# A change to a kernel

A Trainium2 kernel in raw Bass. Each change is traced through the code before it is run; then its result is given, and at the end why.

## The inputs

From the reference program:

~~~python
D_MODEL = 1024
BATCH = 1
SEQ = 256
DEPTH = 2
CHUNK = 64
Q_BLOCK = 128
PLE_DIM = 256
MLA_HEADS = 4
MLA_NOPE = 64
MLA_ROPE = 32
MLA_V = 64
MLA_Q_RANK = 192
MLA_KV_RANK = 128
ROPE_THETA = 10000.0
DIFF_HEADS = 4
DIFF_QK = 64
DIFF_V = 2 * DIFF_QK
SB_HEADS = 4
SB_D = 64
REL_BUCKETS = 32
REL_MAX_DIST = 128
N_EXPERTS = 16
N_GROUPS = 4
EXPERTS_PER_GROUP = N_EXPERTS // N_GROUPS
TOP_K = 2
D_EXPERT = 512
MLA_IN = MLA_Q_RANK + MLA_KV_RANK + MLA_ROPE
DIFF_IN = 2 * DIFF_HEADS * 2 * DIFF_QK + DIFF_HEADS * DIFF_V
SB_IN = 3 * SB_HEADS * SB_D
D_IN = MLA_IN + DIFF_IN + SB_IN
D_MIX = MLA_HEADS * MLA_V + DIFF_HEADS * DIFF_V + SB_HEADS * SB_D
DEEPNORM_ALPHA = (2 * DEPTH) ** 0.25
DEEPNORM_BETA = (8 * DEPTH) ** -0.25
EPS = 1e-5
NEG_INF = -1e30
GLA_HEADS = 4
GLA_DK = 128
GLA_DV = 128
GLA_QK = GLA_HEADS * GLA_DK
GLA_V = GLA_HEADS * GLA_DV
GLA_GATE_RANK = 16
GLA_GATE_NORM = 16.0
GLA_CHUNK = 64
GMLP_GROUPS = 4
GMLP_GROUP_CH = 128
GMLP_CHUNK = 128
MOBA_HEADS = 4
def setup_inputs(seed=0):
    out = dict(first_inputs(seed))
    for name, value in second_inputs(seed + 1).items():
        if name != "x":
            out[name + "_2"] = value
    return out
def setup_inputs(seed=0):
    import zlib
    import numpy as np
    out = dict(_drawn_inputs(seed))
    spreads = {}
    factors = {'mla_q_norm': 8.0,
     'mla_kv_norm': 4.767,
     'w_gate_up_2': 2.763,
     'b_gate_2': 7.772,
     'gla_norm_w_2': 27.333,
     'gmlp_ln_g_2': 51.629,
     'gmlp_ln_b_2': 48.596,
     'gmlp_b_s_2': 2.992}
    for name, (base, spread) in spreads.items():
        noise = np.random.default_rng([zlib.crc32(name.encode()), seed]).standard_normal(out[name].shape)
        drawn = base * np.exp(spread * noise) if base else spread * noise
        out[name] = __import__('jax').numpy.asarray(drawn.astype(out[name].dtype))
    for name, factor in factors.items():
        out[name] = (out[name] * factor).astype(out[name].dtype)
    return out
~~~

## The kernel

This version passes the check below. Parts that the changes do not touch are left out, as marked.

~~~python
from contextlib import ExitStack
import numpy as np
import concourse.mybir as mybir
F32 = mybir.dt.float32
F32R = mybir.dt.float32r
I32 = mybir.dt.int32
ALU = mybir.AluOpType
ACT = mybir.ActivationFunctionType
AX = mybir.AxisListType
P = 128
SLOTS = P // 2
GROUP = 4
S = 256
NT = S // P
D = 1024
KD = D // P
DEPTH = 2
ALPHA = float((2 * DEPTH) ** 0.25)
# ... lines 19 to 33 left out
C_IDENT, C_TRI, C_ONES, C_SBKEEP, C_SBNEG, C_CAUSAL, C_CHUNK, C_SCAN, C_COL, C_RANK, C_SWAP, C_IOTA, C_FOLD = (
# ... lines 35 to 141 left out
class Signals:
# ... lines 143 to 151 left out
    def mark(self, name, *label, by=1):
        self.count[name] = self.count.get(name, 0) + by
        if label:
            self.value[name, label] = self.count[name]
        return self.sem(name), by
    def landing(self, name, *label):
        return self.mark(name, *label, by=16)
    def also(self, name, *label):
        self.value[name, label] = self.count[name]
    def at(self, name, *label):
        return self.sem(name), self.value[name, label] if self.counted else 1
    def now(self, name):
        return self.sem(name), self.count.get(name, 0)
class Banks:
# ... lines 166 to 171 left out
        for sig, old in sorted({f for b in banks for f in self.former[b]}):
# ... lines 173 to 177 left out
    def take(self, pe, label, by, n=1, among=8):
        b = self.turn % among
        if b + n > among:
            b = 0
        self.turn = b + n
        return self.hold(pe, label, list(range(b, b + n)), by)
    def wait_free(self, pe, bank):
        for sig, label in sorted({f for f in self.former[bank] if f}):
            pe.wait_ge(*self.signals.at(sig, label))
    def of(self, label):
        return self.first.get(label, 0)
# ... lines 189 to 196 left out
def build(nc, a, out):
    with ExitStack() as ctx:
        def sb(name, shape, dt=F32):
            return ctx.enter_context(nc.sbuf_tensor(name, shape, dt))
        sig = Signals(lambda name: ctx.enter_context(nc.semaphore(name)))
        banks = Banks(sig)
# ... lines 203 to 210 left out
        hT = (sb("hT_hi", [P, KD, S], F32R), sb("hT_lo", [P, KD, S], F32R))
# ... lines 212 to 219 left out
        y_e = (sb("expert_rows_hi", [P, 2, 512], F32R), sb("expert_rows_lo", [P, 2, 512], F32R))
# ... lines 221 to 229 left out
        PS = ctx.enter_context(nc.psum_tensor("PS", [P, 8, 512], F32))
        ident = const[:, C_IDENT:C_IDENT + P]
        tri, ones = const[:, C_TRI:C_TRI + P], const[:, C_ONES:C_ONES + P]
        before = const[:, C_SBKEEP:C_SBKEEP + P]
        fold = const[:, C_FOLD:C_FOLD + SLOTS]
        chunk_mask = const[0:64, C_CHUNK:C_CHUNK + 64]
        swap32 = const[0:32, C_SWAP:C_SWAP + 32]
# ... lines 237 to 243 left out
        def two_banks(b, n=4):
            return PS[:, b:b + 2, :].rearrange("p b n -> p (b n)").rearrange("p (h s) -> p h s", h=n)
# ... lines 246 to 333 left out
        def transpose(pe, o, i):
            n = i.shape[0]
            return pe.transpose(o, i, const[0:n, C_IDENT:C_IDENT + n])
        def project_T(pe, names, x, by, KC=KD, among=8, between=None, norm=None):
            for name in names:
                u = use(pe, name)
                b = banks.take(pe, name, by, among=among)
                for j in range(u.n // P):
                    if j and between is not None:
                        take_steps(between, 2)
                    for k in range(KC):
                        if norm and j == 0 and k % 4 == 0:
                            pe.wait_ge(*sig.at("dve_took", f"{norm} T1{k // 4}"))
# ... lines 347 to 349 left out
        def project_T_wide(pe, names, x, by, KC=KD, among=8):
            for name in names:
                u = use(pe, name)
                for c in range(2):
                    b = banks.take(pe, f"{name} c{c}", by, among=among)
# ... lines 355 to 361 left out
        def project_rows(pe, label, names, n, x, by, among=8, at=None, between=None, norm=None):
            if norm:
                keep_clock(pe, banks.turn % among, 8)
                turn_tile(pe, norm, 0)
            b = [banks.hold(pe, f"{label} t{t}", (at[t],), by) if at else banks.take(pe, f"{label} t{t}", by, among=among)
                 for t in range(NT)]
            k0 = 0
            for name in names:
                if k0 and between is not None:
                    between()
                u = use(pe, name)
                if norm:
                    keep_clock(pe, banks.turn % among, 4)
                for t in range(NT):
                    if norm and t:
                        turn_tile(pe, norm, 1)
                    for k in range(u.k):
                        kk = k0 + k
                        if norm and kk % 4 == 0:
                            pe.wait_ge(*sig.at("dve_took", f"{norm} T{t}{kk // 4}"))
                        last = rows_still(pe, PS[:, b[t], 0:n], u, at_k(x, kk, t * P, (t + 1) * P), at_k(u.pair, k, 0, n),
                                          kk == 0, kk == KD - 1, t == k == 0)
                    if t == 0 and name == names[-1]:
                        last.then_inc(*sig.mark("ps", f"{label} t0"))
                last.then_inc(*sig.mark("ps", name))
                k0 += u.k
            sig.also("ps", f"{label} t1")
        def accumulate_rows(pe, names, x, k_of, label, first, final, ready=(), turns=False, midway=None):
# ... lines 390 to 394 left out
            for group in groups:
                for t in range(NT):
                    if t and midway is not None:
                        midway()
                    kk = k_of
                    for i, name in enumerate(group):
# ... lines 401 to 413 left out
                        if t == NT - 1:
                            last.then_inc(*sig.mark("ps", name))
                        elif sp:
                            last.then_inc(*sig.mark("ps", f"{label} t0"))
# ... lines 418 to 424 stand in the diff
                    turn_tile(pe, norm, 0)
                b = banks.take(pe, name, by, among=among)
                if norm:
                    keep_clock(pe, banks.turn % among, 4)
# ... lines 429 to 436 stand in the diff
                        last = rows_still(pe, PS[:, b, t * S:(t + 1) * S], u, at_k(x, k, t * P, (t + 1) * P),
                                          at_k(u.pair, k, 0, S), k == 0, k == KD - 1, t == k == 0)
                    if norm and t == 0:
                        last.then_inc(*sig.mark("ps", f"{name} t0"))
                last.then_inc(*sig.mark("ps", name))
        def turn_tile(pe, label, t):
            for half in range(2):
                pe.wait_ge(*sig.at("norm_dve", f"{label} new{t}{half}"))
                b = banks.hold(pe, f"{label} T{t}{half}", (4 + 2 * t + half,), "dve_took")
# ... lines 446 to 448 left out
                last.then_inc(*sig.mark("ps", f"{label} T{t}{half}"))
# ... lines 450 to 453 left out
        def turn_probs(pe, label, source, pairs, ok):
            pe.wait_ge(*ok)
            for i, b in enumerate(pairs):
# ... lines 457 to 469 left out
        def scores(pe, label, t, kq, at=None):
            n, nb = seg(t)[1], 1 if t == 0 else 2
            b = banks.take(pe, label, "act_took", n=nb) if at is None else banks.hold(
# ... lines 473 to 477 left out
        def project_takes(e, feed, names, who, put):
            for i, name in enumerate(names):
                feed(name)
                if put is not None:
                    e.wait_ge(*sig.at("ps", name))
                    put(PS[:, banks.of(name), :].rearrange("p (j s) -> p j s", j=2), 2 * i).then_inc(*sig.mark(who, name))
        def rows_takes(e, feed, label, names, who, put):
            feed(*names)
            if put is not None:
# ... lines 487 to 495 left out
        def turned_hi(act, label, t):
            for half in range(2):
                name = f"{label} T{t}{half}"
                act.wait_ge(*sig.at("ps", name))
                hi_part(act, hT[0][turned_slices(t, half)], one_bank(banks.of(name), 4)).then_inc(*sig.mark("hT_hi", name))
        def turned_lo(dve, label, t):
            for half in range(2):
                name, sl = f"{label} T{t}{half}", turned_slices(t, half)
                dve.wait_ge(*sig.at("hT_hi", name))
                lo_part(dve, hT[1][sl], one_bank(banks.of(name), 4), hT[0][sl]).then_inc(*sig.mark("dve_took", name))
# ... lines 506 to 550 left out
        def squares(act, src, total, *label, dst=None, scale=1.0):
            act.wait_ge(*sig.now("junk_act"))
            act.activation((unread if dst is None else dst)[:, 0:src.shape[1]], src, ACT.Square, scale=scale, accum_out=total).then_inc(
# ... lines 554 to 569 left out
        def softmax_scale(dve, label, st, dst, n, chain):
# ... lines 571 to 573 left out
            dve.tensor_tensor(dst, dst, bcast_last(st[:, 8:12], n), ALU.mult).then_inc(*sig.mark(chain, f"{label} probs"))
# ... lines 575 to 577 left out
        def step(e, chain, ins, *label):
            ins.then_inc(*sig.mark(chain, *label))
            e.wait_ge(*sig.now(chain))
# ... lines 581 to 596 left out
        def tables_sync(sp):
# ... lines 598 to 600 left out
            sp.dma_start(relb[:, :, :], a["bias_rows"]).then_inc(*sig.landing("tables_in"))
            sp.dma_start(const[:, :], a["consts"]).then_inc(*sig.landing("tables_in", "all"))
# ... lines 603 to 607 left out
        def small_sync(sp):
            for dst, src in ((b1cols[:, :, 0], a["mla_q_norm"][:, 0:P]), (b1cols[0:64, :, 1], a["mla_q_norm"][:, P:Q_RANK]),
                             (b1cols[:, :, 2], a["mla_kv_norm"]), (b1cols[:, :, 3], a["diff_subln"]),
                             (b2cols[:, :, 4], a["gla_norm_w_2"])):
                sp.dma_start(dst, src.rearrange("l p -> p l")).then_inc(*sig.landing("small_in"))
# ... lines 613 to 615 left out
            sp.dma_start(rb_row[:, :], a["router_b"].partition_broadcast(P)).then_inc(*sig.landing("small_in"))
            sp.dma_start(rw[:, :, :], a["router_w"].rearrange("(k p) e -> p k e", p=P)).then_inc(*sig.landing("small_in"))
            sp.dma_start(h[:, :, :], a["x"][0].rearrange("(t p) d -> p t d", p=P)).then_inc(*sig.landing("small_in", "all"))
        def tables_scalar(act):
# ... lines 620 to 624 left out
            for i in range(16):
# ... lines 626 to 631 left out
                act.dma_start(bias_by_head[:, :, 2 * i:2 * i + 2, :].rearrange("c h q k -> (c h) q k"),
                              landing16[:, i % 2, :, :]).then_inc(*sig.landing(f"bias_out{i % 2}", i))
# ... lines 634 to 757 left out
        def tensor_block1(pe, tables, l):
# ... lines 759 to 791 left out
            pe.matmul(PS[64:96, b, 0:S], swap32, kraw, start=True, stop=True).then_inc(*sig.mark("ps", n_("kr swap")))
# ... lines 793 to 804 left out
            for t in range(NT):
# ... lines 806 to 809 left out
                transpose(pe, PS[:, b, 2 * P:3 * P], crow[:, t, Q_RANK:]).then_inc(*sig.mark("ps", n_(f"crow T{t}")))
# ... lines 811 to 889 left out
            pe.wait_ge(*sig.at("ple_dve", n_("p")))
            u = use(pe, n_("ple proj"))
            banks.turn = 1
            for half in range(2):
                for t in range(NT):
# ... lines 895 to 898 left out
                    last.then_inc(*sig.mark("ps", n_(f"ple proj {half}{t}")))
# ... lines 900 to 902 left out
        def scalar_block1(act, feed, tables, l):
# ... lines 904 to 913 left out
            for name, dst in (("diff k0", dkT), ("diff k1", dkT[:, 2:4, :])):
# ... lines 915 to 918 left out
                into(dst)(PS[:, banks.of(n_(name)), :].rearrange("p (j s) -> p j s", j=2), 0).then_inc(
# ... lines 920 to 956 left out
            for t in range(NT):
                act.wait_ge(*sig.at("ps", n_(f"crow T{t}")))
# ... lines 959 to 974 left out
            copy(qf[0:64, :, :], two_banks(banks.of(n_("mla qv")))[0:64, :, :]).then_inc(*sig.mark("act_took", n_("mla qv")))
# ... lines 976 to 988 left out
            for t in range(NT):
# ... lines 990 to 992 left out
                for hd in range(4):
                    squares(act, orow1[:, t, hd, :], so1[:, 4 * t + hd:4 * t + hd + 1], n_("diff squares"),
                            dst=mem(9216, 512), scale=st_diff[0][t][:, 8 + hd:9 + hd])
# ... lines 996 to 1019 left out
            for half in range(2):
                for t in range(NT):
                    name = n_(f"ple proj {half}{t}")
                    act.wait_ge(*sig.at("ps", name))
                    copy(ple[:, t, 512 * half:512 * half + 512], PS[:, banks.of(name), :]).then_inc(*sig.mark("act_took", name))
# ... lines 1025 to 1029 left out
        def vector_block1(dve, feed, tables, l):
# ... lines 1031 to 1053 left out
            dve.wait_ge(*sig.at("ps", n_("kr swap")))
            step(dve, "dve_took", dve.tensor_tensor(kr2, PS[64:96, banks.of(n_("kr swap")), 0:S], sin1[64:96, :], ALU.mult),
                 n_("kr swap"))
# ... lines 1057 to 1107 left out
            step(dve, "dve_took", dve.tensor_tensor(qr2, qv[96:128, :, :], bcast_mid(sin1[96:128, :], 4), ALU.mult), n_("mla qv"))
# ... lines 1109 to 1162 left out
            lo_part(dve, opb[1][:, 0:2, :], pT, opb[0][:, 0:2, :]).then_inc(*sig.mark("ple_dve", n_("p")))
# ... lines 1164 to 1189 left out
        ple = mem(4096, 2 * D).rearrange("p (t n) -> p t n", t=NT)
# ... lines 1191 to 1194 left out
        sc, sel, slot, pick1, pick2, gate = (mem(8448 + 32 * i, 32).rearrange("p (t e) -> p t e", t=NT) for i in range(6))
# ... lines 1196 to 1202 left out
        x_e = tuple(flat2(v).rearrange("p (k e c s) -> p k e c s", k=4, e=GROUP, c=2) for v in hT)
# ... lines 1204 to 1210 left out
        def tensor_experts(pe, l):
            n_ = lambda name: f"{name} {l}"
            u = use(pe, n_("ple gate 0"))
            gate0 = banks.take(pe, n_("ple gate 0"), "act_took", among=4)
            def first_gate(t):
                for k in range(KD):
                    if k % 4 == 0:
                        pe.wait_ge(*sig.at("dve_took", n_("ln1") + f" T{t}{k // 4}"))
                    last = rows_still(pe, PS[:, gate0, t * S:(t + 1) * S], u, at_k(hT, k, t * P, (t + 1) * P),
# ... lines 1220 to 1226 left out
            b = banks.take(pe, n_("router"), "act_took", among=4)
            for k in range(KD):
                last = product3(pe, PS[0:16, b, 0:S], at_k(rw_s, k, 0, 16), at_k(hT, k, 0, S), k == 0, k == KD - 1)
            last.then_inc(*sig.mark("ps", n_("router")))
            first_gate(1).then_inc(*sig.mark("ps", n_("ple gate 0")))
            pe.wait_ge(*sig.at("act_took", n_("router")))
            b = banks.take(pe, n_("router T"), "dve_took", among=4)
            for t in range(NT):
                last = transpose(pe, PS[:, b, 16 * t:16 * t + 16], scT[0:16, t * P:(t + 1) * P])
            last.then_inc(*sig.mark("ps", n_("router T")))
            project_tiles(pe, (n_("ple gate 1"), n_("ple gate 2")), hT, "act_took", among=4)
            pe.wait_ge(*sig.at("route_dve", n_("gate")))
            b = banks.take(pe, n_("counts"), "dve_took", among=4)
            pe.matmul(PS[:, b, 0:16], before, pick1[:, 0, :], start=True, stop=True)
            pe.matmul(PS[:, b, 16:32], before, pick1[:, 1, :], start=True, stop=False)
# ... lines 1242 to 1254 stand in the diff
                for j in range(2):
                    last = pe.matmul(PS[:, b, j * S:(j + 1) * S], one_hot[:, e_ + j:e_ + j + 1].to_broadcast([16, P]),
                                     gT[:, :], start=True, stop=True)
                last.then_inc(*sig.mark("ps", n_(f"spread {e_}")))
            def pick(group):
                pe.wait_ge(*sig.at("moe_pool", n_(f"columns {group}")))
                for k in range(KD):
                    b = banks.take(pe, n_(f"pick {group} {k}"), "dve_took" if k % 2 else "act_took", among=4)
# ... lines 1263 to 1267 left out
                b = banks.take(pe, n_(f"pick gate {group}"), "dve_took", among=4)
# ... lines 1269 to 1280 left out
            def up(e_, which):
                b = banks.take(pe, n_(f"{which} {e_}"), "act_took", among=4)
# ... lines 1283 to 1292 left out
            def turn_hidden(e_):
                b = banks.take(pe, n_(f"turn {e_}"), "dve_took", among=4)
# ... lines 1295 to 1300 left out
            def down(e_):
                us = [units[place[n_(f"down {e_} {i}")]] for i in range(2)]
                b = [banks.take(pe, n_(f"down {e_} half {half}"), "dve_took", among=4) for half in range(2)]
# ... lines 1304 to 1306 left out
                pe.wait_ge(*sig.at("moe_dve", n_(f"hidden {e_}")))
# ... lines 1308 to 1333 left out
            pe.wait_ge(*sig.at("moe_dve", n_("h split")))
# ... lines 1335 to 1353 left out
            pe.wait_ge(*sig.at("route_dve", n_("flag")))
        def scalar_experts(act, feed, l):
# ... lines 1356 to 1360 left out
            def take_gate(i):
# ... lines 1362 to 1365 left out
                else:
                    act.wait_ge(*sig.at("ple_dve", n_(f"gated {i - 2}")))
# ... lines 1368 to 1421 left out
            act.wait_ge(*sig.at("route_dve", n_("flag")))
        def route_vector(dve, l):
# ... lines 1424 to 1439 left out
            dve.wait_ge(*sig.at("ps", n_("router T")))
            step(dve, "dve_took", dve.tensor_copy(sc, PS[:, banks.of(n_("router T")), 0:32].rearrange("p (t e) -> p t e", t=NT)),
                 n_("router T"))
# ... lines 1443 to 1455 left out
            step(dve, c, dve.tensor_scalar(slot, pick1, NEG, None, ALU.mult))
            step(dve, c, dve.tensor_tensor(sel, sel, slot, ALU.add))
# ... lines 1458 to 1464 left out
            dve.tensor_tensor(gate, gate, col1.to_broadcast([P, NT, 16]), ALU.mult).then_inc(*sig.mark(c, n_("gate")))
            yield
        def counts_vector(dve, l):
            n_ = lambda name: f"{name} {l}"
            c = "route_dve"
            dve.wait_ge(*sig.at("ps", n_("counts")))
            b = banks.of(n_("counts"))
            dve.scalar_tensor_tensor(slot, pick1, -1000.0, PS[:, b, 0:32].rearrange("p (t e) -> p t e", t=NT), ALU.mult,
                                     ALU.add).then_inc(*sig.mark(c))
            dve.tensor_reduce(most, PS[:, b, 32:48], AX.X, ALU.max).then_inc(*sig.mark("dve_took", n_("counts")))
            dve.wait_ge(*sig.now(c))
            dve.tensor_scalar(slot, slot, 1000.0, None, ALU.add).then_inc(*sig.mark(c, n_("slots")))
            dve.wait_ge(*sig.at("dve_took", n_("counts")))
            dve.tensor_scalar(flags[:, l:l + 1], most, float(SLOTS), None, ALU.is_gt).then_inc(*sig.mark(c, n_("flag")))
        def vector_experts(dve, feed, l):
            n_ = lambda name: f"{name} {l}"
            route = route_vector(dve, l)
            def gate_rows(i):
                dve.wait_ge(*sig.at("act_took", n_(f"ple gate {i}")))
                v = ple[:, :, 256 * i:256 * i + 256]
                dve.tensor_tensor(v, v, sg_of(i).rearrange("p (t n) -> p t n", t=NT), ALU.mult).then_inc(
                    *sig.mark("ple_dve", n_(f"gated {i}")))
            feed(n_("ple gate 0"))
            take_steps(route, 48)
            feed(n_("ple gate 1"))
            gate_rows(0)
            for t in range(NT):
# ... lines 1492 to 1509 stand in the diff
                    dve.wait_ge(*sig.at("ps", name))
                    dve.tensor_copy(picked_to(k), picked_from(name)).then_inc(*sig.mark("dve_took", name))
                name = n_(f"pick gate {group}")
                dve.wait_ge(*sig.at("ps", name))
                dve.tensor_copy(gate_of(group), PS[:, banks.of(name), 0:GROUP]).then_inc(*sig.mark("dve_took", name))
            def turn_hidden(e_):
                name = n_(f"turn {e_}")
                dve.wait_ge(*sig.at("moe_act", n_(f"silu {e_}")))
                dve.tensor_tensor(hidT, sil, PS[:, banks.of(name), 256:512], ALU.mult).then_inc(*sig.mark("dve_took", name))
                dve.wait_ge(*sig.at("moe_act", name))
                lo_part(dve, hid_e[e_ % 2][:, :, 1, :], hidT.rearrange("p (k s) -> p k s", k=4),
                        hid_e[e_ % 2][:, :, 0, :]).then_inc(*sig.mark("moe_dve", n_(f"hidden {e_}")))
            def down(e_):
                feed(n_(f"down {e_} 0"), n_(f"down {e_} 1"))
                for half in range(2):
                    name = n_(f"down {e_} half {half}")
                    dve.wait_ge(*sig.at("moe_act", name))
                    dve.scalar_tensor_tensor(y_e[1][:, half, :], PS[:, banks.of(name), :],
# ... lines 1528 to 1537 stand in the diff
                if e_ > 0:
                    turn_hidden(e_ - 1)
                if e_ < N_EXP:
                    feed(n_(f"up {e_} 0"), n_(f"up {e_} 1"))
                    if e_ % GROUP == GROUP - 1 and e_ + 1 < N_EXP:
# ... lines 1543 to 1545 left out
        def gpsimd_experts(pool, l):
            n_ = lambda name: f"{name} {l}"
            def hot_columns(group):
                for t in range(NT):
                    for j in range(GROUP):
                        e_ = GROUP * group + j
                        last = pool.tensor_scalar(to_slot[:, t, j, :], const[:, C_IOTA:C_IOTA + SLOTS], slot[:, t, e_:e_ + 1],
# ... lines 1553 to 1557 left out
            pool.wait_ge(*sig.at("route_dve", n_("slots")))
# ... lines 1559 to 1570 left out
            pool.wait_ge(*sig.at("route_dve", n_("flag")))
# ... lines 1572 to 1615 left out
        def vector_again(dve, l):
# ... lines 1617 to 1620 left out
            step(dve, c, dve.scalar_tensor_tensor(gate, slot, float(SLOTS), gate, ALU.is_ge, ALU.mult), "ready")
# ... lines 1622 to 1633 left out
        def sync_again(sp, l):
            for e_ in range(N_EXP):
                sp.wait_ge(*(sig.at(f"again{l}_pe", f"down {e_ - 1}") if e_ else sig.at(f"again{l}_dve", "ready")))
                for j, n in enumerate(("gate", "up")):
                    sp.dma_start(again_w[j].rearrange("p (k n) -> p k n", k=KD),
                                 a["w_" + n][l, e_].rearrange("(p k) n -> p k n", p=P)).then_inc(
                        *sig.landing(f"again{l}_up_in", e_))
                sp.wait_ge(*sig.at(f"again{l}_pe", f"up {e_}"))
                sp.dma_start(again_w[0].rearrange("p (k n) -> p k n", k=4),
                             a["w_down"][l, e_].rearrange("(k p) n -> p k n", p=P)).then_inc(
                    *sig.landing(f"again{l}_down_in", e_))
# ... lines 1645 to 1651 left out
        vz = mem(12544, 1024).rearrange("p (t n) -> p t n", t=NT)
        kdT, kinv = la, ebn
        sigT = [la, ebp]
        mT = mem(1024, 2048).rearrange("p (c s) -> p c s", c=KD)
        MTT = mem(6144, 1536).rearrange("p (h n) -> p h n", h=4)
# ... lines 1657 to 1662 stand in the diff
        sg_ws = pslot[:, 1024:1536].rearrange("p (g n) -> p g n", g=4)
        sg_bs = pslot[:, 1536:2048].rearrange("p (g n) -> p g n", g=4)
        bc16 = ebn.rearrange("p h (c n) -> p (h c) n", c=4)
        la16 = la.rearrange("p h (c n) -> p (h c) n", c=4)
# ... lines 1667 to 1674 left out
        def tensor_block2(pe, l):
            L = lambda *names: tuple(f"{n} {l}" for n in names)
            n_ = lambda name: f"{name} {l}"
            project_tiles(pe, L("gla v0"), hT, "act_took", among=4, norm="ln2 1" if l == 0 else "ln2b 0")
            project_tiles(pe, L("gla v1"), hT, "act_took")
            project_T(pe, L("gla q0", "gla q1"), hT, "act_took")
            pe.wait_ge(*sig.at("lr_dve", l))
            b = banks.take(pe, n_("lr T"), "act_took")
            for k in range(KD):
                last = product3(pe, PS[0:16, b, 0:S], at_k(lr_s, k, 0, 16), at_k(hT, k, 0, S), k == 0, k == KD - 1)
            last.then_inc(*sig.mark("ps", n_("lr T")))
            project_T(pe, L("gla k0"), hT, "dve_took")
            pe.wait_ge(*sig.at("params_in", n_("lr")))
            pe.wait_ge(*sig.at("act_took", n_("lr T")))
            b = banks.take(pe, n_("gate pre"), "act_took", n=2)
            for hd in range(4):
                last = pe.matmul(two_banks(b)[:, hd, :], lr_up[:, hd * P:(hd + 1) * P], lrT[0:16, :], start=True, stop=True)
            last.then_inc(*sig.mark("ps", n_("gate pre")))
            project_T(pe, L("gla k1"), hT, "dve_took")
            project_T(pe, L("gla g0", "gla g1", "gmlp u0"), hT, "act_took")
            pe.wait_ge(*sig.at("gla_dve", n_("k decayed")))
            for t in range(NT):
                b = banks.take(pe, n_(f"kd T{t}"), "dve_took")
                for hd in range(4):
                    last = transpose(pe, PS[:, b, hd * P:(hd + 1) * P], kdT[:, hd, t * P:(t + 1) * P])
                last.then_inc(*sig.mark("ps", n_(f"kd T{t}")))
            project_T(pe, L("gmlp u1"), hT, "act_took")
            pe.wait_ge(*sig.at("gla_dve", n_("k grown")))
            b = banks.take(pe, n_("gla at"), "act_took")
            for hd in range(4):
                for c in range(4):
                    r0 = 64 * (c % 2)
                    last = pe.matmul(PS[r0:r0 + 64, b, (2 * hd + c // 2) * 64:(2 * hd + c // 2) * 64 + 64],
# ... lines 1708 to 1710 left out
            pe.wait_ge(*sig.at("act_took", n_("gla v1")))
            for c in range(3):
                b, r0 = banks.take(pe, n_(f"gla kv{c}"), "dve_took"), 64 * (c % 2)
                for hd in range(4):
                    last = pe.matmul(one_bank(b, 4)[:, hd, :], kdr[r0:r0 + 64, c // 2, hd, :], gv[r0:r0 + 64, c // 2, hd, :],
                                     start=True, stop=True)
                last.then_inc(*sig.mark("ps", n_(f"gla kv{c}")))
            def gla_rows(t):
# ... lines 1719 to 1721 left out
                b = banks.take(pe, n_(f"gla o{t}"), "act_took")
                for hd in range(4):
                    o = one_bank(b, 4)[:, hd, :]
                    for c in (2 * t, 2 * t + 1):
                        r0 = 64 * (c % 2)
                        last = pe.matmul(o[r0:r0 + 64, :], at_[r0:r0 + 64, 2 * hd + t, :], gv[r0:r0 + 64, t, hd, :],
                                         start=True, stop=c == 0)
                        if c:
                            last = pe.matmul(o[r0:r0 + 64, :], gq[:, hd, c * 64:c * 64 + 64], st_[:, c - 1, hd, :],
                                             start=False, stop=True)
                last.then_inc(*sig.mark("ps", n_(f"gla o{t}")))
            project_rows(pe, n_("gmlp v"), L("gmlp v0", "gmlp v1"), 512, hT, "act_took", between=lambda: gla_rows(0))
            gla_rows(1)
            project_T(pe, L("mix q0", "mix q1"), hT, "act_took")
            pe.wait_ge(*sig.at("gla_dve", n_("rows")))
            for t in range(NT):
                b = banks.take(pe, n_(f"gla y{t}"), "dve_took")
# ... lines 1739 to 1755 stand in the diff
            for g_ in range(4):
                for n in range(NT):
                    last = pe.matmul(two_banks(b)[:, g_, n * P:(n + 1) * P], vz[:, n, g_ * P:(g_ + 1) * P], sg_ws[:, g_, :],
                                     start=True, stop=True)
            last.then_inc(*sig.mark("ps", n_("gmlp vs")))
            pe.wait_ge(*sig.at("mix_dve", n_("k rope")))
            for t in range(NT):
                scores(pe, n_(f"mix s{t}"), t, lambda hd, t, n: (mq[:, hd, t * P:(t + 1) * P], mk[:, hd, 0:n]))
            def gate_and_branch(i):
                for half in range(2):
                    project_T(pe, L(f"branch gate {i}{half}0", f"branch gate {i}{half}1"), hT, "act_took")
# ... lines 1767 to 1769 left out
            turn_probs(pe, n_("mix"), MIX, (4, 6), sig.at("mix_dve", n_("mix s1") + " probs"))
            gate_and_branch(1)
            pe.wait_ge(*sig.at("act_took", n_("mix") + " turn0"))
            pe.wait_ge(*sig.at("dve_took", n_("mix") + " turn1"))
            b = banks.take(pe, n_("mix y"), "act_took opb_dve", n=2, among=4)
            for hd in range(4):
                last = values_T(pe, PS[:, b + hd // 2, (hd % 2) * S:(hd % 2 + 1) * S], mvv, MTT, hd)
            last.then_inc(*sig.mark("ps", n_("mix y")))
# ... lines 1778 to 1783 left out
            project_T(pe, L("ff1 0"), hT, "act_took", among=4, norm=n_("ln1b"))
            for i in range(N_STAGE):
                if i + 1 < N_STAGE:
                    project_T(pe, L(f"ff1 {i + 1}"), hT, "act_took", among=4)
# ... lines 1788 to 1792 left out
        def scalar_block2(act, feed, l):
# ... lines 1794 to 1796 left out
            into = lambda dst: lambda view, c: copy(dst[:, c:c + 2, :], view)
            through = lambda dst, f: lambda view, c: act.activation(dst[:, c:c + 2, :], view, f)
            into_rows = lambda dst: lambda view, t: copy(dst[:, t, :, :], view.rearrange("p (h d) -> p h d", h=4))
            for i, name in enumerate(L("gla v0", "gla v1")):
# ... lines 1801 to 1807 left out
            for i, name in enumerate(L("gla q0", "gla q1")):
# ... lines 1809 to 1813 left out
            act.wait_ge(*sig.at("ps", n_("lr T")))
            copy(lrT[0:16, :], PS[0:16, banks.of(n_("lr T")), 0:S]).then_inc(*sig.mark("act_took", n_("lr T")))
            feed(n_("gla k1"))
            act.wait_ge(*sig.at("ps", n_("gate pre")))
            for hd in range(4):
                last = act.activation(la[:, hd, :], two_banks(banks.of(n_("gate pre")))[:, hd, :], ACT.Identity,
# ... lines 1820 to 1830 left out
            for i, name in enumerate(L("gla g0", "gla g1")):
# ... lines 1832 to 1839 left out
            def gla_rows(t):
                act.wait_ge(*sig.at("ps", n_(f"gla o{t}")))
                step(act, "act_took", copy(orow2[:, t, :, :], one_bank(banks.of(n_(f"gla o{t}")), 4)), n_(f"gla o{t}"))
                for hd in range(4):
                    squares(act, orow2[:, t, hd, :], so2[:, 4 * t + hd:4 * t + hd + 1], n_("gla squares"), dst=unread2)
            feed(n_("gmlp v0"))
            gla_rows(0)
            rows_takes(act, feed, n_("gmlp v"), L("gmlp v1"), "act_took",
                       lambda view, t: act.activation(vz[:, t, :], view, ACT.Gelu))
            gla_rows(1)
            feed(n_("mix q0"))
# ... lines 1851 to 1861 stand in the diff
            for i, name in enumerate(L("mix k0", "mix k1")):
                if i:
# ... lines 1864 to 1869 stand in the diff
                softmax_scalar(act, n_(f"mix s{t}"), t, MIX_SCALE, st_mix[t], MIX[:, :, k0:k0 + n], "mix_dve")
            def gate_and_branch(i):
                for half in range(2):
                    if i:
                        act.wait_ge(*(sig.at("merge_dve", n_(f"merged {i - 1} {half}2")) if i > 1 else
# ... lines 1875 to 1882 left out
            turn_takes(act, n_("mix"), 4, 0, MTT, copy).then_inc(*sig.mark("act_took", n_("mix") + " turn0"))
            gate_and_branch(1)
            act.wait_ge(*sig.at("ps", n_("branch 11")))
            act.wait_ge(*sig.at("ps", n_("mix y")))
            hi_part(act, opb[0][:, :, :], two_banks(banks.of(n_("mix y")))).then_inc(*sig.mark("act_took", n_("mix y")))
# ... lines 1888 to 1912 left out
        def vector_block2(dve, feed, l):
            L = lambda *names: tuple(f"{n} {l}" for n in names)
            n_ = lambda name: f"{name} {l}"
            into = lambda dst: lambda view, c: dve.tensor_copy(dst[:, c:c + 2, :], view)
            feed(*L("gla v0", "gla v1", "gla q0"))
# ... lines 1918 to 1947 left out
            for t in range(NT):
                dve.wait_ge(*sig.at("ps", n_(f"kd T{t}")))
                dve.tensor_copy(kdr[:, t, :, :], one_bank(banks.of(n_(f"kd T{t}")), 4)).then_inc(
                    *sig.mark("dve_took", n_(f"kd T{t}")))
# ... lines 1952 to 1962 left out
            feed(*L("gmlp v0", "gmlp v1"))
# ... lines 1964 to 1973 left out
            feed(n_("mix q0"))
# ... lines 1975 to 1982 left out
            feed(n_("mix q1"))
# ... lines 1984 to 1992 left out
            for t in range(NT):
                v, s6 = vz[:, t, :], sz[t]
                dve.wait_ge(*sig.at("gmlp_pool", n_(f"rstd {t}")))
                step(dve, c, dve.scalar_tensor_tensor(v, v, s6[:, 4:5], sg_g, ALU.mult, ALU.mult))
                dve.tensor_tensor(v, v, sg_b, ALU.add).then_inc(*sig.mark(c, n_("v norm")))
            cos, sin = bcast_mid(cos2[0:32, :], 4), bcast_mid(sin2[0:32, :], 4)
# ... lines 1999 to 2007 stand in the diff
            feed(n_("mix k0"))
            feed(n_("mix k1"))
            turn_angles(mq, "q")
            feed(n_("mix v0"))
            feed(n_("mix v1"))
            turn_angles(mk, "k")
            dve.wait_ge(*sig.at("ps", n_("gmlp vs")))
            vs = two_banks(banks.of(n_("gmlp vs")))
            for n in range(NT):
                s = slice(n * P, (n + 1) * P)
                dve.tensor_tensor(zT[:, :, s], vs[:, :, s], sg_bs, ALU.add).then_inc(*sig.mark("dve_took", n_("gmlp vs")))
# ... lines 2019 to 2021 left out
            for t in range(NT):
                k0, n = seg(t)
                softmax_vector(dve, n_(f"mix s{t}"), t, MIX_SCALE, st_mix[t], lambda v: dve.tensor_tensor(
                    v[:, :, n - P:n], v[:, :, n - P:n], bcast_mid(causal, 4), ALU.add), "mix_dve")
                softmax_scale(dve, n_(f"mix s{t}"), st_mix[t], MIX[:, :, k0:k0 + n], n, "mix_dve")
# ... lines 2027 to 2040 left out
                            dve.tensor_tensor(m, view, s, ALU.mult).then_inc(*sig.mark("dve_took", name))
                        else:
                            step(dve, "dve_took", dve.tensor_tensor(s, view, s, ALU.mult), name)
# ... lines 2044 to 2052 left out
            turn_takes(dve, n_("mix"), 6, 1, MTT, dve.tensor_copy).then_inc(*sig.mark("dve_took", n_("mix") + " turn1"))
            gate_and_branch(1)
            dve.wait_ge(*sig.at("act_took", n_("mix y")))
            lo_part(dve, opb[1][:, :, :], two_banks(banks.of(n_("mix y"))), opb[0][:, :, :]).then_inc(
                *sig.mark("opb_dve", n_("branch 2")))
            sig.also("opb_dve", n_("mix y"))
# ... lines 2059 to 2061 left out
            norm_vector(dve, n_("ln1b"), ALPHA)
# ... lines 2063 to 2096 left out
        def x_in(sp):
            for i in range(2):
                sp.dma_start(x_raw[:, 4 * i:4 * i + 4, :], a["xT"][512 * i:512 * i + 512, :].rearrange(
                    "(k p) s -> p k s", p=P)).then_inc(*sig.landing("x_in", "all"))
        def param(sp, label, *pairs):
            for dst, src in pairs:
                sp.dma_start(dst, src).then_inc(*sig.landing("params_in", label))
# ... lines 2104 to 2111 left out
        def before_unit(sp, name, l):
# ... lines 2113 to 2118 left out
            if name == "w_o 0":
# ... lines 2120 to 2123 left out
                sp.dma_start(pT, a["pT"][l].rearrange("(k p) s -> p k s", p=P)).then_inc(*sig.landing("p_in", l))
# ... lines 2125 to 2145 left out
        def sync_program(sp):
# ... lines 2147 to 2152 left out
            for l, end in enumerate(ends):
# ... lines 2154 to 2157 left out
                sp.wait_ge(*sig.at("route_dve", f"flag {l}"))
# ... lines 2159 to 2184 left out
        def scalar_program(act):
            feed, tables = Feed(act, split_scalar), tables_scalar(act)
            for i in range(2):
                act.wait_ge(*sig.at("x_in", "all"))
                hi_part(act, hT[0][:, 4 * i:4 * i + 4, :], x_raw[:, 4 * i:4 * i + 4, :]).then_inc(*sig.mark("xT_act", i))
# ... lines 2190 to 2199 left out
        def vector_program(dve):
            feed, tables = Feed(dve, split_vector), tables_vector(dve)
            for i in range(2):
                dve.wait_ge(*sig.at("xT_act", i))
                lo_part(dve, hT[1][:, 4 * i:4 * i + 4, :], x_raw[:, 4 * i:4 * i + 4, :],
                        hT[0][:, 4 * i:4 * i + 4, :]).then_inc(*sig.mark("xT_dve", i))
            for l in range(DEPTH):
                vector_block1(dve, feed, tables, l)
                vector_experts(dve, feed, l)
                dve.wait_ge(*sig.at("route_dve", f"flag {l}"))
# ... lines 2210 to 2246 left out
        sig.restart(counted=True)
# ... lines 2248 to 2272 left out
~~~

## The check

Each version is built for the chip and then run in the instruction-level simulator with its race detector on. The run must end, and the outputs must be finite and agree with the reference within bounds. A version can fail by a data race, a semaphore race, a deadlock, NaN or inf, wrong values, a read of memory that it has not written, or a refusal by the build. The simulator fills memory that was never written with NaN and refuses most reads of bytes that still belong to an earlier tile. The race detector takes semaphore waits and drains, with what follows from them, as order. Queue order serves between TensorE's matmuls and transposes, except in the row-tile case below; on another engine it does not order a compute instruction's write after an earlier compute instruction's read, whatever the distance. It also counts as data races, when nothing orders them, two engines on one PSUM bank and 32-partition quadrant, reads included; two matmuls from different row tiles of one tiling mode into one bank and quadrant; and two Pool instructions in which different Q7 cores both read or both write the same 16 partitions, the cores being counted from each operand's start partition. A wait on an engine's compute instruction covers its earlier compute instructions. Most reads of SBUF or PSUM bytes last written under another tensor's name are refused, padding included.

## Change 1, to the kernel above

~~~diff
--- before.py
+++ after.py
@@ -418,7 +418,7 @@
                 k_of, begun = kk, True
             if final:
                 sig.also("ps", f"{label} t1")
-        def project_tiles(pe, names, x, by, among=8, norm=None, midway=None):
+        def project_tiles(pe, names, x, by, among=8, norm=None):
             for name in names:
                 u = use(pe, name)
                 if norm:
@@ -429,8 +429,6 @@
                 for t in range(NT):
                     if norm and t:
                         turn_tile(pe, norm, 1)
-                    if midway is not None and t:
-                        midway()
                     for k in range(KD):
                         if norm and k % 4 == 0:
                             pe.wait_ge(*sig.at("dve_took", f"{norm} T{t}{k // 4}"))
@@ -1242,13 +1240,12 @@
             pe.matmul(PS[:, b, 16:32], ones, pick1[:, 0, :], start=False, stop=True)
             pe.matmul(PS[:, b, 32:48], ones, pick1[:, 0, :], start=True, stop=False)
             pe.matmul(PS[:, b, 32:48], ones, pick1[:, 1, :], start=False, stop=True).then_inc(*sig.mark("ps", n_("counts")))
-            def slots_turned():
-                pe.wait_ge(*sig.at("route_dve", n_("slots")))
-                b = banks.take(pe, n_("slot T"), "dve_took", among=4)
-                for t in range(NT):
-                    last = transpose(pe, PS[0:16, b, t * P:(t + 1) * P], slot[:, t, :])
-                last.then_inc(*sig.mark("ps", n_("slot T")))
-            project_tiles(pe, (n_("ple gate 3"),), hT, "act_took", among=4, midway=slots_turned)
+            project_tiles(pe, (n_("ple gate 3"),), hT, "act_took", among=4)
+            pe.wait_ge(*sig.at("route_dve", n_("slots")))
+            b = banks.take(pe, n_("slot T"), "dve_took", among=4)
+            for t in range(NT):
+                last = transpose(pe, PS[0:16, b, t * P:(t + 1) * P], slot[:, t, :])
+            last.then_inc(*sig.mark("ps", n_("slot T")))
             pe.wait_ge(*sig.at("dve_took", n_("slot T")))
             for e_ in range(0, N_EXP, 2):
                 b = banks.take(pe, n_(f"spread {e_}"), "act_took" if e_ % 4 else "dve_took", among=4)
@@ -1492,18 +1489,22 @@
                 dve.wait_ge(*sig.at("moe_act", n_(f"h hi {t}")))
                 lo_part(dve, h_split[1][:, t, :, :], h_strided[:, t, :, :], h_split[0][:, t, :, :]).then_inc(
                     *sig.mark("moe_dve", n_("h split")))
+            feed(n_("ple gate 2"))
+            gate_rows(1)
             counts_vector(dve, l)
-            gate_rows(1)
+            feed(n_("ple gate 3"))
+            gate_rows(2)
+            gate_rows(3)
             dve.wait_ge(*sig.at("ps", n_("slot T")))
             dve.tensor_copy(gT[:, :], PS[0:16, banks.of(n_("slot T")), 0:S]).then_inc(*sig.mark("dve_took", n_("slot T")))
-            feed(n_("ple gate 2"))
-            gate_rows(2)
             for e_ in range(0, N_EXP, 4):
                 dve.wait_ge(*sig.at("ps", n_(f"spread {e_}")))
                 dve.tensor_copy(slot_b[:, e_:e_ + 2, :], one_bank(banks.of(n_(f"spread {e_}")), 2)).then_inc(
                     *sig.mark("dve_took", n_(f"spread {e_}")))
-            feed(n_("ple gate 3"))
-            gate_rows(3)
+            dve.wait_ge(*sig.at("ple_dve", n_("gated 3")))
+            for t in range(NT):
+                dve.scalar_tensor_tensor(h[:, t, :], h[:, t, :], ALPHA, ple[:, t, :], ALU.mult, ALU.add).then_inc(
+                    *sig.mark("moe_dve", n_("h and ple")))
             def pick(group):
                 for k in range(1, KD, 2):
                     name = n_(f"pick {group} {k}")
@@ -1528,10 +1529,6 @@
                                              gate_of(e_ // GROUP)[:, e_ % GROUP:e_ % GROUP + 1], y_e[0][:, half, :].bitcast(F32),
                                              ALU.mult, ALU.subtract).then_inc(*sig.mark("dve_took", name))
             pick(0)
-            dve.wait_ge(*sig.at("ple_dve", n_("gated 3")))
-            for t in range(NT):
-                dve.scalar_tensor_tensor(h[:, t, :], h[:, t, :], ALPHA, ple[:, t, :], ALU.mult, ALU.add).then_inc(
-                    *sig.mark("moe_dve", n_("h and ple")))
             for e_ in range(N_EXP + 1):
                 if e_ < N_EXP:
                     feed(n_(f"gate {e_} 0"), n_(f"gate {e_} 1"))
@@ -1657,6 +1654,7 @@
         MIX = mem(9728, 1536).rearrange("p (h n) -> p h n", h=4)
         yT = zT = tmpr = mem(7680, 1024).rearrange("p (h s) -> p h s", h=4)
         mq, mk, mvv = gq, sgT, orow2
+        swapped = {w: y_e[i][0:32, :, :].bitcast(F32).rearrange("p a (b s) -> p (a b) s", b=2) for i, w in enumerate("qk")}
         lr_up = pslot[0:16, 0:512]
         lr_raw = pslot[:, 512:512 + KD * 16].rearrange("p (k n) -> p k n", k=KD)
         sg_g, sg_b = pslot[:, 0:512], pslot[:, 512:1024]
@@ -1739,17 +1737,9 @@
                 for hd in range(4):
                     last = transpose(pe, PS[:, b, hd * P:(hd + 1) * P], orow2[:, t, hd, :])
                 last.then_inc(*sig.mark("ps", n_(f"gla y{t}")))
-            def swap(dst, w):
-                pe.wait_ge(*sig.at("act_took", n_(f"mix {w}1")))
-                b = banks.take(pe, n_(f"mix {w} swap"), "dve_took", n=2)
-                for j in range(2):
-                    last = pe.matmul(two_banks(b)[0:32, 2 * j:2 * j + 2, :], swap32, dst[0:32, 2 * j:2 * j + 2, :], start=True,
-                                     stop=True)
-                last.then_inc(*sig.mark("ps", n_(f"mix {w} swap")))
             project_T(pe, L("mix k0"), hT, "act_took")
-            swap(mq, "q")
             project_T(pe, L("mix k1"), hT, "act_took")
-            project_rows(pe, n_("mix v"), L("mix v0", "mix v1"), 512, hT, "act_took", between=lambda: swap(mk, "k"))
+            project_rows(pe, n_("mix v"), L("mix v0", "mix v1"), 512, hT, "act_took")
             pe.wait_ge(*sig.at("gmlp_dve", n_("v norm")))
             pe.wait_ge(*sig.at("gmlp_pool", n_("causal")))
             b = banks.take(pe, n_("gmlp vs"), "dve_took", n=2)
@@ -1851,11 +1841,17 @@
             for t in range(NT):
                 act.wait_ge(*sig.at("gmlp_dve", n_(f"centred {t}")))
                 squares(act, vz[:, t, :], sz[t][:, 2:3], n_(f"gmlp squares {t}"), dst=unread2)
+            def swap(dst, w):
+                act.wait_ge(*sig.at("act_took", n_(f"mix {w}1")))
+                for r0 in (0, 16):
+                    act.dma_start(swapped[w][r0:r0 + 16, :, :], dst[16 - r0:32 - r0, :, :]).then_inc(
+                        *sig.landing(f"{w}_swapped", n_("mix")))
             for i, name in enumerate(L("mix q0", "mix q1")):
                 if i:
                     feed(name)
                 act.wait_ge(*sig.at("ps", name))
                 into(mq)(PS[:, banks.of(name), :].rearrange("p (j s) -> p j s", j=2), 2 * i).then_inc(*sig.mark("act_took", name))
+            swap(mq, "q")
             feed(n_("mix k0"))
             act.wait_ge(*sig.at("dve_took", n_("gla y1")))
             hi_part(act, opb[0][:, :, :], yT).then_inc(*sig.mark("opb_act", n_("branch 0")))
@@ -1864,6 +1860,7 @@
                     feed(name)
                 act.wait_ge(*sig.at("ps", name))
                 into(mk)(PS[:, banks.of(name), :].rearrange("p (j s) -> p j s", j=2), 2 * i).then_inc(*sig.mark("act_took", name))
+            swap(mk, "k")
             rows_takes(act, feed, n_("mix v"), L("mix v0", "mix v1"), "act_took", into_rows(mvv))
             for t in range(NT):
                 k0, n = seg(t)
@@ -1999,9 +1996,8 @@
             if l == 0:
                 dve.wait_ge(*sig.at("tab_act", "rope 1"))
             def turn_angles(dst, w):
-                dve.wait_ge(*sig.at("ps", n_(f"mix {w} swap")))
-                step(dve, "dve_took", dve.tensor_tensor(tmpr[0:32, :, :], two_banks(banks.of(n_(f"mix {w} swap")))[0:32, :, :],
-                                                        sin, ALU.mult), n_(f"mix {w} swap"))
+                dve.wait_ge(*sig.at(f"{w}_swapped", n_("mix")))
+                step(dve, "mix_dve", dve.tensor_tensor(tmpr[0:32, :, :], swapped[w], sin, ALU.mult))
                 step(dve, "mix_dve", dve.tensor_tensor(dst[0:32, :, :], dst[0:32, :, :], cos, ALU.mult))
                 step(dve, "mix_dve", dve.tensor_tensor(dst[0:32, :, :], dst[0:32, :, :], tmpr[0:32, :, :], ALU.add),
                      n_(f"{w} rope"))
~~~

### Trace

1. Hunks in order.
 - `project_tiles`: the `midway` parameter and its call are dropped.
 - `tensor_experts`: the `slots` wait and the two transposes into `slot T` move after all of `ple gate 3`.
 - `vector_experts`: `feed`, `gate_rows`, `counts_vector`, the `slot T` copy and the spread copies are reordered; the `h and ple` update moves ahead of `pick(0)`.
 - New view `swapped` over `y_e[0]` and `y_e[1]`, rows 0 to 31.
 - `tensor_block2`: both `swap` calls (two PSUM banks each) go, with the wait on `mix {w}1`.
 - `scalar_block2`: four ACT DMAs per layer, on new semaphores `q_swapped` and `k_swapped`.
 - `turn_angles`: waits on those semaphores and reads SBUF instead of PSUM.

2. Callers of `project_tiles`. The printed ones pass `among` and `norm`; the only printed `midway=` was `slots_turned`, now inlined. `accumulate_rows` has its own `midway` and is untouched.

3. Bank order of the expert prologue. Before, `project_tiles` took the gate 3 bank and then, at t=1, `slot T` took the next. Now the order is again gate 3, then `slot T`. Counting relatively from gate 0 on bank 0: router 1, router T 2, gate 1 on 3, gate 2 on 0, counts 1, gate 3 on 2, slot T 3, spread 0 on 0, spread 2 on 1, spread 4 on 2, spread 6 on 3. Former users are unchanged, so every wait in `hold` is the same wait. `b` inside `slots_turned` was local; the later spread loop assigns `b` itself.

4. Does the new DVE order deadlock? DVE now runs gate 0, route, gate 1 and `gate_rows(0)`, h split, `feed` gate 2, `gate_rows(1)`, counts, `feed` gate 3, `gate_rows(2)`, `gate_rows(3)`, slot T, spreads.
 - `counts_vector` waits `ps counts`. PE reaches it after gates 1 and 2 and `route_dve gate`, all supplied by earlier DVE work and ACT.
 - `gate_rows(2)` waits `act_took` gate 2, whose ACT step waits `gated 0`: already marked.
 - `gate_rows(3)` waits `act_took` gate 3, whose ACT step waits `gated 1`: already marked. PE's gate 3 no longer waits on `slots` midway, and `slots` is marked earlier anyway.
 - Only then does DVE copy slot T, for which PE waits before spread 0.

5. Could ACT sit on a spread before taking gate 3? The body of `scalar_experts` is left out. The bank table bounds this: spread 4 reuses gate 3's bank, so PE cannot issue spread 4, or ACT's spread 6, until ACT has taken gate 3. Only a placement between ACT's spread 2 and spread 6 would close a cycle, and no printed line puts it there. This remains a small residual.

6. `feed`. Its body is left out, but the sequence of names is unchanged: gate 0, 1, 2, 3. Previously `feed("ple gate 2")` stood after counts, which PE issues after using gate 2, so feeding must run ahead of use. Now `feed` of gate 2 comes sooner, and `feed` of gate 3 follows counts while PE can finish gate 3 alone. A slot released by gate 3 or earlier is therefore reachable.

7. The `h` update. It writes `h` in place; among the earlier readers are ACT's `h hi` and DVE's `lo_part` on `h_strided`. Queue order on DVE does not order a write after an earlier read. The moved block keeps `dve.wait_ge(*sig.at("ple_dve", n_("gated 3")))`, and `gated 3` is issued after both `lo_part`s, so the wait covers them. ACT's read is covered by `wait_ge(*sig.at("moe_act", n_(f"h hi {t}")))`. `ple` is complete after `gated 3`. The `moe_dve` order remains h split, h and ple, hidden, since `pick` marks only `dve_took`.

8. Shape and legality of `swapped`. `y_e[i]` is [128,2,512]; rows 0:32 with b=2 split 512 into 2 by 256, giving [32,4,256]. Each DMA moves [16,4,256] on both sides. For r0=0, rows 0:16 receive dst 16:32; for r0=16, rows 16:32 receive dst 0:16. The bitcast makes the destination F32. `mq` and `mk` fed a plain matmul beside `swap32`, a slice of the F32 `const`, so no dtype change appears. ACT's queue can issue such a plain DMA. The DVE multiply reads `swapped` and `sin2[0:32]`, both starting in quadrant 0, so the different-quadrant hang condition on the Trainium skill's VectorE page does not arise.

9. Semaphore arithmetic. `landing` adds 16 under label `mix l`; the second DMA overwrites the value. Layer 0 records 32, layer 1 records 64. `turn_angles` waits for 32, then 64. Two DMAs share the semaphore, but the wait is for the full total and nothing else increments it, which meets the completion rule on the Trainium skill's DMA page. Layer 1's DMAs come after DVE's layer 0 wait through the whole chain of blocks.

10. Are the DMA sources ready and protected? `swap` does `act.wait_ge(*sig.at("act_took", n_(f"mix {w}1")))` before issuing, which covers both copies into the tensor. DVE rewrites `dst[0:32]` only after the landing, so the DMA read precedes it. PE's scores still wait `mix_dve` `k rope`; that chain includes the DMA waits and hence ACT's writes of rows 32 and up. The removed PE wait on `mix q1` is not missed there.

11. Who owned `y_e` before? The expert code writes it through ACT and DVE and PE reads it. ACT's first `swap` follows `ps mix q1`, issued by PE long after its last expert, and a wait covers earlier instructions; the DVE writes were awaited by PE. In layer 1 the `swap` DMAs' writes follow DVE's layer 0 reads through `k rope`, scores and the norms. The bytes stay under the names `expert_rows_hi/lo`. Other uses in omitted block 2 lines cannot be seen.

12. `tmpr`, which shares bytes with `yT`. Its first write no longer waits on the PE swap. ACT reads `yT` after `mix q1`, so the old PE wait did not cover that read either. The order must come from the branch 0 low part in omitted lines before the v-norm `step`. Those steps wait on later DVE instructions and so cover DVE's own earlier read. Between q and k the final `step` waits, closing the second write.

13. Bank rotation in block 2. Removing two 2-bank takes gives y0, y1, k0, k1, v t0, v t1, vs (2), s0, s1 (2). `take` recomputes waits from `former`. `vs` lands on banks whose users (mix q or earlier) are taken by ACT without needing `vs`. s0 and s1 wait on `k rope`, past every gla y and k take. `turn_probs` holds 4 to 7 after probs, when gate 0 users drain in order; `turn_takes` precedes `gate_and_branch(1)` on both engines. No cycle appears for any starting turn.

14. Does the DMA equal `swap32`? The DMA is an unsigned exchange of two 16-row halves. The content of C_SWAP is left out; if it held minus signs or a pairwise exchange, values would differ. The same matrix serves the MLA rope, where the swapped key is multiplied by `sin1` and added in the same form as `qv[96:128]`. The name and a `sin` table that can carry the sign favour a plain half exchange, without proving it.

15. Weighing. No printed line gives a certain fault. The riskiest new access is the DMA read of `mq`/`mk` beside DVE's in-place rotation, closed by `dve.wait_ge(*sig.at(f"{w}_swapped", n_("mix")))`. Residuals are the sign in C_SWAP (wrong values) and ACT's unseen expert order (deadlock). The forecast is a pass.

Verdict before the run: it passes the check (chance of passing: 85 in 100).

### Result

The version passed the check. It also gave the right result on a Trainium2 chip.

## Why change 1 passed

A near version failed with a semaphore race:

~~~text
SemaphoreRace: Activation (I-13471) increments semaphore 159:swapped from 32 to 48 and is not ordered after DVE (I-14618)'s wait for it >= 32, which can be met by Activation (I-13454) (incremented it to 16), Activation (I-13455) (incremented it to 32) and also by Activation (I-13455) (incremented it to 32) and this update: on hardware the wait may pass after either.
~~~

From that version to this one:

~~~diff
--- before.py
+++ after.py
@@ -1846,5 +1846,5 @@
                 for r0 in (0, 16):
                     act.dma_start(swapped[w][r0:r0 + 16, :, :], dst[16 - r0:32 - r0, :, :]).then_inc(
-                        *sig.landing("swapped", n_(f"mix {w}")))
+                        *sig.landing(f"{w}_swapped", n_("mix")))
             for i, name in enumerate(L("mix q0", "mix q1")):
                 if i:
@@ -1997,5 +1997,5 @@
                 dve.wait_ge(*sig.at("tab_act", "rope 1"))
             def turn_angles(dst, w):
-                dve.wait_ge(*sig.at("swapped", n_(f"mix {w}")))
+                dve.wait_ge(*sig.at(f"{w}_swapped", n_("mix")))
                 step(dve, "mix_dve", dve.tensor_tensor(tmpr[0:32, :, :], swapped[w], sin, ALU.mult))
                 step(dve, "mix_dve", dve.tensor_tensor(dst[0:32, :, :], dst[0:32, :, :], cos, ALU.mult))
~~~

The easiest place to break is the hand-over from the ACT DMAs to `turn_angles`. ACT issues the two q DMAs, then the two k DMAs. Between them it waits on nothing that follows DVE's q wait: DVE runs `feed(n_("mix k1"))` before `turn_angles(mq, "q")`, so PE and ACT can finish `mix k1` first.

In the near version all four used `"swapped"`. Layer 0 counts 16, 32 for q and 48, 64 for k, and DVE's q wait is for 32. The message names I-13454 (to 16), I-13455 (to 32) and I-13471 (32 to 48). By those counts I-13471 is likely the first k DMA. I-13455 plus it also makes 32, with I-13454 still in flight and half of `swapped["q"]` unwritten.

The rule is in the message and on the Trainium skill's DMA page: DMAs in flight on one semaphore can fill each other's count. The page reports stale reads on trn2; no chip run of the near version is shown.

`*sig.landing(f"{w}_swapped", n_("mix")))` gives q and k their own semaphores. Each wait, 32 in layer 0 and 64 in layer 1, then needs every DMA issued on it so far. Layer 1's DMAs follow layer 0's waits through `k rope` and the scores. The kernel before had no such DMAs: PE marked `ps`.

The trace in hindsight. The forecast was right. Step 9 decided it: each wait is for the full total and nothing else increments that semaphore, which is exactly what the near version lacked.

Step 13 is false in one case it claims to include. "`vs` lands on banks whose users (mix q or earlier) are taken by ACT" fails if `gla y0` is on bank 1. The six takes fill 1 to 6, the two-bank take wraps to 0 and 1, and bank 1 belongs to `gla y0`, taken by DVE (`"dve_took"`). That read does not need `vs`, so no cycle follows.

Steps 5, 6 and 12 rested on left-out lines, and step 14 on a guess about C_SWAP. The pass settles ACT's expert order and the plain half exchange.

To carry over. When an on-chip exchange becomes several DMAs, check for each semaphore wait whether a later DMA on that semaphore is ordered neither after the wait nor after the increments that it counts; if so, and the wait can then be met by one set of increments and also by another, give the batches separate semaphores or have the issuing engine wait for the first batch's full count before the second, and check that the next layer's increments follow this layer's wait or the increments that it counts.
